# A change to a kernel

A Trainium2 kernel in raw Bass. Each change is traced through the code before it is run; then its result is given, and at the end why.

## The inputs

From the reference program:

~~~python
D_MODEL = 1024
BATCH = 1
SEQ = 256
DEPTH = 4
CHUNK = 64
QBLOCK = 128
ROPE_THETA = 10000.0
EPS = 1e-6
N_MIXERS = 3
N_A = (DEPTH + 2) // 3
N_B = (DEPTH + 1) // 3
N_C = DEPTH // 3
A_WIDTH = D_MODEL
CONV_WIDTH = 3
B_HEADS = 16
B_HEAD_DIM = 64
B_WIDTH = B_HEADS * B_HEAD_DIM
IDX_HEADS = 8
IDX_DIM = 64
IDX_ROPE_DIM = 32
TOPK_MAX = 256
B_IN_COLS = 4 * B_WIDTH + IDX_HEADS * IDX_DIM + IDX_DIM + IDX_HEADS
C_HEADS = 16
C_Q_LORA = 384
C_KV_LORA = 256
C_NOPE = 64
C_ROPE = 32
C_V = 64
C_QK = C_NOPE + C_ROPE
C_WIDTH = C_HEADS * C_V
C_IN_COLS = C_Q_LORA + C_KV_LORA + C_ROPE + C_WIDTH
DEPTH_2 = 2
N_MIXERS_2 = 2
EXPAND = 2
D_INNER = EXPAND * D_MODEL
POOL_WINDOWS = (2, 4, 8, 16)
N_POOL_GROUPS = len(POOL_WINDOWS)
POOL_GROUP_DIM = D_INNER // N_POOL_GROUPS
SB_HEADS = 16
SB_QK_DIM = 64
SB_V_DIM = D_INNER // SB_HEADS
SB_QK_WIDTH = SB_HEADS * SB_QK_DIM
Q_BLOCK = 128
RMS_EPS = 1e-6
N_POOL_LAYERS = (DEPTH_2 + 1) // 2
N_SB_LAYERS = DEPTH_2 // 2
def setup_inputs(seed=0):
    out = dict(first_inputs(seed))
    for name, value in second_inputs(seed + 1).items():
        if name != "x":
            out[name + "_2"] = value
    return out
def setup_inputs(seed=0):
    import zlib
    import numpy as np
    out = dict(_drawn_inputs(seed))
    spreads = {}
    factors = {'b_norm': 2.781,
     'b_q_norm': 8.0,
     'b_k_norm': 8.0,
     'c_norm': 8.0,
     'c_q_lat_norm': 8.0,
     'c_kv_lat_norm': 8.0,
     'c_q_norm': 8.0,
     'c_k_norm': 8.0,
     'norm_g_2': 4.042,
     'pool_scale_2': 7.192,
     'norm_f_2': 2.712}
    for name, (base, spread) in spreads.items():
        noise = np.random.default_rng([zlib.crc32(name.encode()), seed]).standard_normal(out[name].shape)
        drawn = base * np.exp(spread * noise) if base else spread * noise
        out[name] = __import__('jax').numpy.asarray(drawn.astype(out[name].dtype))
    for name, factor in factors.items():
        out[name] = (out[name] * factor).astype(out[name].dtype)
    return out
~~~

## The kernel

This version passes the check below. Parts that the changes do not touch are left out, as marked.

~~~python
from contextlib import ExitStack
import numpy as np
import concourse.bass as bass
from concourse import mybir
F32 = mybir.dt.float32
F32R = mybir.dt.float32r
I32 = mybir.dt.int32
ACT = mybir.ActivationFunctionType
ALU = mybir.AluOpType
ds = bass.ds
P = 128
D = 1024
T = 256
NK = D // P
NT = T // P
SLOT = 4096
EPS = 1e-6
NEG = -1.0e30
HIDDEN = -1.0e38
TAKEN = -3.0e38
TOPK = 64
HEADS = 16
W384 = 384
MAGIC = 12582912.0
TWO_PI = (6.28125, 0.0019350051879882812, float(np.float32(2 * np.pi - 6.28125 - 0.0019350051879882812)))
PI_SAFE = 3.1415925
A0, B0, C0, A1, P0, S0, END = 0, 10, 22, 36, 46, 62, 78
G_A, G_CW, G_CB, G_B, G_C, G_N2, G_NF = 0, 16, 64, 80, 88, 96, 112
G_QL, G_KVL, G_BQ, G_BK, G_CQ, G_CK, G_PS = 120, 123, 125, 126, 127, 128, 129
G_CK1 = 145
G_COLS = 146
C_ID, C_ONE, C_TRI, C_RB, C_RI, C_SEL1, C_SEL2, C_INV = 0, 128, 256, 384, 512, 640, 671, 701
C_COLS = 703
# ... lines 34 to 38 left out
    for col, block, half, used in ((C_RB, 64, 32, 64), (C_RI, 64, 16, 32)):
# ... lines 40 to 57 left out
    head_sel = np.repeat(np.eye(HEADS), 64, 1).astype(np.float32)
    return c, chunk, stick, count.reshape(1, 4 * T), head_sel
class Chain:
    def __init__(self, eng, sem):
        self.eng, self.sem, self.n, self.reg, self.per = eng, sem, 0, None, 0
    def value(self):
        return self.n if self.reg is None else self.reg * self.per + self.n
    def link(self, ins):
        self.n += 1
        ins.then_inc(self.sem, 1)
        self.eng.wait_ge(self.sem, self.value())
    def enter(self, reg, first, per):
        self.reg, self.per, self.n, self.start = reg, per, self.n - first * per, self.n
    def leave(self, trips):
        used = self.n + 0
        self.reg, self.n = None, self.start + trips * self.per
        return used
def build(nc, a, out):
    ctx = ExitStack()
    with ctx:
        base = [16512]
        def at(name, shape, dt, offset):
            return nc.alloc_sbuf_tensor_at(name, shape, dt, offset=offset)
        def put(name, shape, dt=F32):
            n = int(np.prod(shape[1:])) * 4
            offset = base[0]
            base[0] = (offset + n + 31) // 32 * 32
            return at(name, shape, dt, offset)
# ... lines 86 to 90 left out
        xh, xl = put("xh", [P, NK, T], F32R), put("xl", [P, NK, T], F32R)
        yh_at = base[0]
        yh, yl = put("yh", [P, NK, T], F32R), put("yl", [P, NK, T], F32R)
        sqx = at("sqx", [P, NK, T], F32, xh_at)
        sqy = at("sqy", [P, NK, T], F32, yh_at)
        arena_at = base[0]
        arena = put("arena", [P, 48, T])
        tile_bytes = 4 * T
        y2h = at("y2h", [P, NK, T], F32R, arena_at)
        y2l = at("y2l", [P, NK, T], F32R, arena_at + 8 * tile_bytes)
        pad = [at(f"pad{i}", [P, 4, T + 16], F32, arena_at + (16 + 5 * i) * tile_bytes) for i in range(3)]
        ph = at("ph", [P, 4, T], F32R, arena_at + 31 * tile_bytes)
        pl = at("pl", [P, 4, T], F32R, arena_at + 35 * tile_bytes)
        upad = at("upad", [P, T + 2], F32, arena_at + 18 * tile_bytes)
        xrow = at("xrow", [P, NT, D], F32, arena_at)
        grow = at("grow", [P, 2, P], F32, arena_at + 22 * tile_bytes)
        vB = at("vB", [P, NT, 1024], F32, arena_at + 16 * tile_bytes)
        vC = at("vC", [P, NT, 1024], F32, arena_at + 32 * tile_bytes)
        vS = at("vS", [P, NT, 2048], F32, arena_at + 16 * tile_bytes)
        score = at("score", [P, W384], F32, arena_at + 37 * tile_bytes)
        relu = [at(f"relu{i}", [P, W384], F32, arena_at + 37 * tile_bytes + 4 * W384 * (i + 1)) for i in range(2)]
        head_sel = at("head_sel", [HEADS, 64 * HEADS], F32, arena_at + 42 * tile_bytes)
        yrow = at("yrow", [P, NT, D], F32, arena_at + 16 * tile_bytes)
        count = at("count", [P, 4 * T], F32, arena_at + 43 * tile_bytes)
        cst = put("cst", [P, C_COLS])
        ident, ones, tri = (cst[:, c:c + P] for c in (C_ID, C_ONE, C_TRI))
        rotB, rotI = cst[:, C_RB:C_RB + P], cst[:, C_RI:C_RI + P]
        G = put("G", [P, G_COLS])
        table = put("table", [P, 4, T])
        mask = put("mask", [P, W384])
# ... lines 121 to 127 left out
        work = put("work", [P, 6, W384])
        ytmp = put("ytmp", [P, T])
        ropeA = work[:, 0:2, 0:T]
        assert base[0] <= 229344, base[0]
        acc = ctx.enter_context(nc.psum_tensor("acc", [P, 4, 512], F32))
        aux = ctx.enter_context(nc.psum_tensor("aux", [P, 4, 512], F32))
        sems = {}
        def sem(name):
            if name not in sems:
                sems[name] = ctx.enter_context(nc.semaphore(name))
            return sems[name]
# ... lines 139 to 142 left out
        def acc_tile(s, n):
            return acc[:, 2 * s + n // 2, (n % 2) * T:(n % 2) * T + T]
        def logit_buf(h):
            return work[:, (0, 1, 4)[h % 3], :], stat[:, h % 3, :]
        def aux_tile(n):
            return aux[:, n // 2, (n % 2) * T:(n % 2) * T + T]
# ... lines 149 to 156 left out
            shapes[first] = shapes[first + 1] = (4, 1024)
        for first in (P0 + 12, S0 + 12):
            for u in range(first, first + 4):
                shapes[u] = (4, 1024)
        def unit_shape(u):
            return shapes.get(u, (8, 512))
        def half_cut(u):
            k, c = unit_shape(u)
            return (k + 1) // 2 * c, k * c
        FILL = [(0, 0, 8), (1, 0, 8)] + [(f, 4 * half, 4) for f in range(2, 6) for half in range(2)]
        FILLED = (1, 2, 4, 6, 8, 10)
        def free_slot(eng, u):
            eng.wait_ge(lo_ready, 2 * u - 2)
        @block.sync
        def _(sp):
            def load(u, pieces):
                if u >= 2:
                    free_slot(sp, u)
                for dst, src in pieces:
                    sp.dma_start(dst, src).then_inc(landed[u % 2], 16)
            def slot(u, k, c):
                return raw[u % 2][:, 0:k * c].rearrange("p (k c) -> p k c", k=k)
            def rows(w, k0, k, c0, c):
                return w.rearrange("(k p) c -> p k c", p=P)[:, k0:k0 + k, c0:c0 + c]
            def plain(u, w, k0, c0):
                k, c = unit_shape(u)
                if k % 4 == 0:
                    cuts = [(i * k // 4, k // 4, 0, c) for i in range(4)]
                else:
                    cuts = [(0, k, i * c // 4, c // 4) for i in range(4)]
                load(u, [(slot(u, k, c)[:, ka:ka + kn, ca:ca + cn], rows(w, k0 + ka, kn, c0 + ca, cn))
                         for ka, kn, ca, cn in cuts])
            def conv_layer(u0, j):
                src = a["a_w_in"][j].rearrange("(k p) (s c) -> s p k c", p=P, s=4)
                def step(b, f, guard):
                    dst = slot(b, 8, 512)
                    if guard is not None:
                        sp.wait_ge(lo_ready, guard)
                    for s in range(4):
                        sp.dma_start(dst[:, :, s * P:s * P + P], src[s][:, :, ds(f * P, P)])\
                            .then_inc(landed[b], 16)
                if u0 == 0:
                    for b in range(2):
                        step(b, b, None)
                else:
                    for b in range(2):
                        step(b, b, 2 * (u0 + b) - 2)
                with sp.Fori(1, 4) as i:
                    for b in range(2):
                        step(b, i * 2 + b, i * 4 + 2 * (u0 + b) - 2)
                for h in range(2):
                    plain(u0 + 8 + h, a["a_w_out"][j], 4 * h, 0)
            sp.dma_start(cst[:, :], a["constants"]).then_inc(sem("cst_in"), 16)
            for t in range(NT):
                sp.dma_start(xrow[:, t, :], a["x"][0, t * P:(t + 1) * P, :]).then_inc(sem("x_in"), 16)
# ... lines 212 to 242 left out
                plain(S0 + 12 + h, a["sb_w_out_2"][0], 4 * h, 0)
            for t in range(NT):
                sp.wait_ge(sem("row_ready"), 2 * t + 2)
                sp.dma_start(out[0, t * P:(t + 1) * P, :], yrow[:, t, :]).then_inc(sem("stored"), 16)
            sp.wait_ge(sem("stored"), 16 * NT)
        @block.scalar
        def _(act):
            me = Chain(act, sem("act_chain"))
            A = nc.scalar.activation
            act.dma_start(table[:, 3, :].bitcast(I32), a["positions"].broadcast_to([P, T]))\
                .then_inc(sem("pos_in"), 16)
            act.dma_start(mask[:, :], a["chunk_mask"]).then_inc(sem("mask_in"), 16)
            act.dma_start(head_sel[:, :], a["head_sel"]).then_inc(sem("sel_in"), 16)
            act.wait_ge(sem("grow_clear"), 1)
            n = 0
            for col, name, c in ((G_A, "a_norm", 16), (G_CW, "a_conv_w", 48), (G_CB, "a_conv_b", 16),
                                 (G_B, "b_norm", 8), (G_C, "c_norm", 8), (G_N2, "norm_g_2", 16),
                                 (G_NF, "norm_f_2", 8), (G_QL, "c_q_lat_norm", 3), (G_KVL, "c_kv_lat_norm", 2)):
                act.dma_start(grow[col:col + c, 0, :], a[name].rearrange("(n c) -> n c", c=P))\
                    .then_inc(sem("grow_in"), 16)
            for half in range(2):
                act.dma_start(grow[G_BQ:G_BQ + 1, 0, 64 * half:64 * half + 64], a["b_q_norm"])\
                    .then_inc(sem("grow_in"), 16)
                act.dma_start(grow[G_BK:G_BK + 1, 0, 64 * half:64 * half + 64], a["b_k_norm"])\
                    .then_inc(sem("grow_in"), 16)
            act.dma_start(grow[G_CQ:G_CQ + 1, 0, 0:96], a["c_q_norm"]).then_inc(sem("grow_in"), 16)
            act.dma_start(grow[0:1, 1, 0:96], a["c_k_norm"]).then_inc(sem("grow_in"), 16)
            act.dma_start(grow[17:18, 1, 0:64], a["c_k_norm"][:, 0:64]).then_inc(sem("grow_in"), 16)
            act.dma_start(grow[1:17, 1, :], a["pool_scale_2"].rearrange("(n c) -> n c", c=P))\
                .then_inc(sem("grow_in"), 16)
            def split_half(b, lo, hi):
                A(whi[b][:, lo:hi], raw[b][:, lo:hi], ACT.Copy).then_inc(hi_ready, 1)
            def split(u, part=(0, 1)):
                cut, end = half_cut(u)
                if 0 in part:
                    act.wait_ge(landed[u % 2], 64 * (u // 2 + 1))
                    if u >= 2:
                        act.wait_ge(unit_done, u - 1)
                    split_half(u % 2, 0, cut)
                if 1 in part:
                    split_half(u % 2, cut, end)
            def renorm(m, gain):
                if gain is not None:
                    for n in range(NK):
                        act.wait_ge(sem("x_ready"), 4 * m + n // 2 + 1)
                        A(xh[:, n, :], xT[:, n, :], ACT.Copy, scale=G[:, gain + n:gain + n + 1])\
                            .then_inc(sem("xh_ready"), 1)
                for n in range(2):
                    act.wait_ge(sem("x_ready"), 4 * m + 2 * n + 2)
                    A(arena[:, 4 * n:4 * n + 4, :], xT[:, 4 * n:4 * n + 4, :], ACT.Square)\
                        .then_inc(sem("sq_ready"), 1)
            def root(m):
                act.wait_ge(sem("ms_ready"), m + 1)
                A(rT[:, 2:4], rT[:, 0:2], ACT.Sqrt).then_inc(sem("sd_ready"), 1)
            def y_high(count, dst, src):
                act.wait_ge(sem("y_ready"), count)
                A(dst, src, ACT.Copy).then_inc(sem("yh_ready"), 1)
            y_count = [0]
            def conv_layer(u0, m):
                cgS, zr, sz, yA = (arena[:, n, :] for n in (10, 12, 14, 17))
                def step(b, i, j, u):
                    act.wait_ge(unit_done, u + 1)
                    A(cgS, acc_tile(b, 1), ACT.Copy).then_inc(sem("cg_ready"), 1)
                    act.wait_ge(landed[b], i * 64 + 64 * (u0 // 2 + 2))
                    split_half(b, 0, SLOT // 2)
                    act.wait_ge(sem("zr_ready"), ky + j + 1)
                    A(sz, zr, ACT.Silu).then_inc(sem("sz_ready"), 1)
                    split_half(b, SLOT // 2, SLOT)
                    act.wait_ge(sem("y_ready"), y0 + j + 1)
                    A(yh[:, ds(j, 1), :], yA, ACT.Copy).then_inc(sem("yh_ready"), 1)
                y0 = y_count[0]
                ky = 0 if m == 0 else 8
                for b in range(2):
                    step(b, 0, b, u0 + b)
                with act.Fori(1, 4) as i:
                    for b in range(2):
                        step(b, i, i * 2 + b, i * 2 + (u0 + b))
                y_count[0] += 8
                split(u0 + 10)
# ... lines 322 to 327 left out
                act.wait_ge(sem("angle_ready"), n + 1)
# ... lines 329 to 334 left out
            def squares(dst, src, count):
                act.wait_ge(sem("qk_raw"), count)
                A(dst, src, ACT.Square).then_inc(sem("qk_sq"), 1)
            def head_root(count, buf):
                act.wait_ge(sem("hms_ready"), count)
                A(buf, buf, ACT.Sqrt).then_inc(sem("hsd_ready"), 1)
# ... lines 341 to 355 left out
            def values(v, u, n, s):
                act.wait_ge(unit_done, u + 1)
                for t in range(NT):
                    A(v[:, t, 512 * n:512 * n + 512], acc[:, 2 * s + t, :], ACT.Copy,
                      scale=rT[:, 4 + t:5 + t]).then_inc(sem("v_ready"), 1)
# ... lines 361 to 365 left out
            def silu(t, n, count):
                act.wait_ge(sem("z_raw"), count)
                A(arena[:, t:t + n, :], arena[:, t:t + n, :], ACT.Silu).then_inc(sem("z_ready"), 1)
# ... lines 369 to 474 left out
            for i in range(HEADS + 3):
# ... lines 476 to 490 left out
                    A(work[:, 4 + h % 2, :], work[:, h % 2, :], ACT.Exp).then_inc(sem("a_ready"), 1)
                if i in FILLED:
                    if f % 2:
                        silu(32 + 4 * (f // 2 + 1), 4, 9 + f // 2 + 1)
                        nc.scalar.preload_act_table_set("natural_log_exp_and_others")
                    split(S0 + 8 + f)
                if i >= 3:
                    h = i - 3
                    y_count[0] += 1
                    y_high(y_count[0], (yh if h < 8 else xh)[:, h % 8, :], ytmp[:, :])
            split(S0 + 14)
            split(S0 + 15)
            renorm(6, None)
            root(6)
            act.wait_ge(sem("rt_ready"), 7)
            for t in range(NT):
                for c in range(2):
                    act.wait_ge(sem("out_psum"), 2 * t + c + 1)
                    A(yrow[:, t, 512 * c:512 * c + 512], acc[:, 2 * t + c, :], ACT.Copy,
                      scale=rT[:, 4 + t:5 + t]).then_inc(sem("row_ready"), 1)
        @block.vector
        def _(dve):
            me = Chain(dve, sem("dve_chain"))
            V = nc.vector
            TT, TS, STT = V.tensor_tensor, V.tensor_scalar, V.scalar_tensor_tensor
            def split_half(b, lo, hi):
                TT(wlo[b][:, lo:hi], raw[b][:, lo:hi], whi[b][:, lo:hi].bitcast(F32), ALU.subtract)\
                    .then_inc(lo_ready, 1)
            def split(u):
                cut, end = half_cut(u)
                dve.wait_ge(hi_ready, 2 * u + 1)
                split_half(u % 2, 0, cut)
                dve.wait_ge(hi_ready, 2 * u + 2)
                split_half(u % 2, cut, end)
            def renorm(m, gain):
                if m == 0:
                    dve.wait_ge(sem("x_psum"), 1)
                for c in range(4):
                    if m:
                        if c < 3:
                            dve.wait_ge(sem("out_bank"), 3 * (m - 1) + c + 1)
                        else:
                            dve.wait_ge(unit_done, (A0, B0, C0, A1, P0, S0, END)[m])
                    dst = xT[:, 2 * c:2 * c + 2, :]
                    src = aux[:, c, :].rearrange("p (n t) -> p n t", n=2)
                    if m == 0:
                        V.tensor_copy(dst, src).then_inc(sem("x_ready"), 1)
                    else:
                        TT(dst, src, dst, ALU.add).then_inc(sem("x_ready"), 1)
                    if gain is None:
                        continue
                    for n in (2 * c, 2 * c + 1):
                        dve.wait_ge(sem("x_ready"), 4 * m + c + 1)
                        dve.wait_ge(sem("xh_ready"), 8 * m + n + 1)
                        STT(xl[:, n, :], xT[:, n, :], G[:, gain + n:gain + n + 1], xh[:, n, :].bitcast(F32),
                            ALU.mult, ALU.subtract).then_inc(sem("xl_ready"), 1)
            def newton(x, ms, t):
                me.link(TT(t, x, x, ALU.mult))
                me.link(STT(t, t, -0.5, ms, ALU.mult, ALU.mult))
                return STT(x, t, 1.5, x, ALU.add, ALU.mult)
            def factor(m, square=False, spread=True):
                dve.wait_ge(sem("ssq_done"), m + 1)
                TS(rT[:, 0:2], aux[:, 0, 0:2], 1.0 / D, EPS, ALU.mult, ALU.add).then_inc(sem("ms_ready"), 1)
                dve.wait_ge(sem("ms_ready"), m + 1)
                dve.wait_ge(sem("sd_ready"), m + 1)
                me.link(V.reciprocal(rT[:, 4:6], rT[:, 2:4]))
                newton(rT[:, 4:6], rT[:, 0:2], rT[:, 6:8]).then_inc(sem("rt_ready"), 1)
                if not spread:
                    return
                dve.wait_ge(sem("r_psum"), m + 1)
                me.link(V.tensor_copy(r[:, :], aux[:, 1, 0:T]))
                if square:
                    TT(r2[:, :], r[:, :], r[:, :], ALU.mult).then_inc(sem("r2_ready"), 1)
            def two(ap):
                return ap.rearrange("p (n t) -> p n t", n=2)
            rb = r[:, :].rearrange("p (n t) -> p n t", n=1).broadcast_to([P, 2, T])
            def take(u, t, name, scale=None, s=None):
                dve.wait_ge(unit_done, u + 1)
                for c in range(2):
                    src, dst = two(acc[:, 2 * (u % 2 if s is None else s) + c, :]), arena[:, t + 2 * c:t + 2 * c + 2, :]
                    if scale is None:
                        ins = TT(dst, src, rb, ALU.mult)
                    else:
                        ins = STT(dst, src, scale, rb, ALU.mult, ALU.mult)
                ins.then_inc(sem(name), 1)
            dve.wait_ge(sem("g_psum"), 1)
            me.link(V.tensor_copy(G[:, :], acc[:, 0, 0:G_COLS]))
            renorm(0, G_A)
            split(0)
            split(1)
            factor(0, square=True)
            def conv_layer(u0, j2, k):
                cgS, u0t, zr, bgr, sz, c1, g, yA = (arena[:, n, :] for n in (10, 11, 12, 13, 14, 15, 16, 17))
                w0 = G_CW + 24 * j2
                def col(n, j):
                    return G[:, ds(j + n, 1)]
                def step(b, j, u):
                    dve.wait_ge(unit_done, u + 1)
                    TT(zr, acc_tile(b, 3), r[:, :], ALU.mult).then_inc(sem("zr_ready"), 1)
                    dve.wait_ge(sem("cg_ready"), j + (8 * k + 1))
                    TT(u0t, cgS, acc_tile(b, 2), ALU.mult).then_inc(sem("u0_ready"), 1)
                    TT(bgr, acc_tile(b, 0), r[:, :], ALU.mult).then_inc(sem("acc_free"), 1)
                    dve.wait_ge(hi_ready, u * 2 + 5)
                    split_half(b, 0, SLOT // 2)
                    dve.wait_ge(sem("u_ready"), j + (8 * k + 1))
                    me.link(TS(c1, upad[:, 2:T + 2], col(w0 + 16, j), col(G_CB + 8 * j2, j), ALU.mult, ALU.add))
                    me.link(STT(c1, upad[:, 1:T + 1], col(w0 + 8, j), c1, ALU.mult, ALU.add))
                    me.link(STT(c1, upad[:, 0:T], col(w0, j), c1, ALU.mult, ALU.add))
                    dve.wait_ge(hi_ready, u * 2 + 6)
                    split_half(b, SLOT // 2, SLOT)
                    dve.wait_ge(sem("gate_ready"), j + (8 * k + 1))
                    TT(yA, c1, g, ALU.mult).then_inc(sem("y_ready"), 1)
                for b in range(2):
                    step(b, b, u0 + b)
                with dve.Fori(1, 4) as i:
                    me.enter(i, 1, 6)
                    for b in range(2):
                        step(b, i * 2 + b, i * 2 + (u0 + b))
                me.leave(3)
            conv_layer(A0, 0, 0)
            split(A0 + 10)
            dve.wait_ge(sem("pos_in"), 16)
            me.link(V.tensor_copy(arena[:, 0, :], table[:, 3, :].bitcast(I32)))
            for n in range(2):
                ang = arena[:, 1, :]
                me.link(TS(ang, arena[:, 0, :], cst[:, C_INV + n:C_INV + n + 1], None, ALU.mult))
                for s, quarter in ((0, 0.25), (1, 0.0)):
                    k_, w_ = arena[:, 2, :], work[:, 2 * n + s, 0:T]
                    me.link(TS(k_, ang, float(1 / (2 * np.pi)), quarter, ALU.mult, ALU.add))
                    me.link(TS(k_, k_, MAGIC, None, ALU.add))
                    me.link(TS(k_, k_, MAGIC, None, ALU.subtract))
                    me.link(STT(w_, k_, -TWO_PI[0], ang, ALU.mult, ALU.add))
                    me.link(STT(w_, k_, -TWO_PI[1], w_, ALU.mult, ALU.add))
                    me.link(STT(w_, k_, -TWO_PI[2], w_, ALU.mult, ALU.add))
                    if quarter:
                        me.link(TS(w_, w_, float(np.pi / 2), None, ALU.add))
                    TS(w_, w_, -PI_SAFE, PI_SAFE, ALU.max, ALU.min).then_inc(sem("angle_ready"), 1)
            renorm(1, G_B)
            split(B0 + 1)
            factor(1)
            take(B0, 32, "idx_raw")
            split(B0 + 2)
            u = B0 + 1
            dve.wait_ge(unit_done, u + 1)
            TT(arena[:, 36, :], acc_tile(1, 0), r[:, :], ALU.mult).then_inc(sem("idx_raw"), 1)
            for t in range(NT):
# ... lines 637 to 640 left out
            def rope_sin(rows, sin, b):
                n = rope_n[0]
                dve.wait_ge(sem("rot_psum"), n + 1)
                if n >= 2:
                    dve.wait_ge(sem("rope_done"), n - 1)
                TT(work[rows, 2 + n % 2, 0:T], aux[rows, 3, 0:T], sin[rows], ALU.mult)\
                    .then_inc(sem("sin_ready"), 1)
                rope_n[0] += 1
            ALL = slice(0, P)
# ... lines 650 to 671 left out
            def head_mean(count, buf, src, width):
                dve.wait_ge(sem("ssq_heads"), count)
                TS(buf, src, 1.0 / width, EPS, ALU.mult, ALU.add).then_inc(sem("hms_ready"), 1)
            def head_factor(n, sd, ms, t, src, width):
                dve.wait_ge(sem("hsd_ready"), n)
                me.link(V.reciprocal(sd, sd))
                me.link(TS(ms, src, 1.0 / width, EPS, ALU.mult, ALU.add))
                newton(sd, ms, t).then_inc(sem("hr_ready"), 1)
            head_mean(1, work[0:16, 4, 0:T], aux[0:16, 0, 0:T], 64)
            take(B0 + 4, 8, "qk_raw")
            split(B0 + 6)
            head_factor(1, work[0:16, 4, 0:T], r2[0:16, :], ytmp[0:16, :], aux[0:16, 0, 0:T], 64)
            def top64(lo, hi):
                s = score[:, lo:hi]
                me.link(STT(s, mask[:, lo:hi], HIDDEN / NEG, s, ALU.mult, ALU.add))
                for _ in range(TOPK // 8):
                    me.link(V.max(top8[:, :], s))
                    me.link(V.match_replace(s, top8[:, :], s, TAKEN))
                TS(pick[:, lo:hi], s, (HIDDEN + TAKEN) / 2, NEG, ALU.is_gt, ALU.mult).then_inc(sem("picked"), 1)
            top64(0, P)
            take(B0 + 5, 12, "qk_raw")
            split(B0 + 7)
            top64(P, W384)
            def norm_tile(n, tile, rows, gain):
                dve.wait_ge(sem("bc_psum"), n + 1)
                STT(tile, tile, G[rows, gain:gain + 1], aux[rows, 2, 0:T], ALU.mult, ALU.mult)\
                    .then_inc(sem("normed"), 1)
            def rope_group(tiles, rows, gain, sin, bc0, rot_rows):
                for i, tile in enumerate(tiles):
                    norm_tile(bc0 + i, tile, rows, gain)
                    if i:
                        rope_sin(rot_rows, sin, 0)
                rope_sin(rot_rows, sin, 0)
# ... lines 705 to 717 left out
            def gate(t, z0, bank, n):
                dve.wait_ge(sem("pv_done"), n)
                if gate_n[0]:
                    dve.wait_ge(sem("yl_ready"), gate_n[0])
                TT(ytmp[:, :], acc[:, bank, 0:T], arena[:, z0 + t, :], ALU.mult).then_inc(sem("y_ready"), 1)
                gate_n[0] += 1
            gate_n = [8]
# ... lines 725 to 785 left out
            def copy_heads(u, rows, t):
                dve.wait_ge(unit_done, u + 1)
                for c in range(2):
                    ins = V.tensor_copy(arena[rows, t + 2 * c:t + 2 * c + 2, :], two(acc[:, 2 * (u % 2) + c, :])[rows])
                ins.then_inc(sem("qk_raw"), 1)
# ... lines 791 to 833 left out
                    dve.wait_ge(sem("yl_ready"), 32 + g)
# ... lines 835 to 878 left out
            for i in range(HEADS + 3):
                if i < HEADS:
                    dve.wait_ge(sem("z_psum"), i + 1)
                    if i >= 2:
                        dve.wait_ge(sem("a_ready"), i - 1)
                    TT(work[:, i % 2, :], aux[:, i % 2, 0:W384], mask[:, :], ALU.add).then_inc(sem("zs_ready"), 1)
                if i in FILLED:
                    f = FILLED.index(i)
                    if f % 2:
                        take(S0 + 6 + f, 32 + 4 * (f // 2 + 1), "z_raw", s=1)
                if 1 <= i <= HEADS:
                    h = i - 1
                    dve.wait_ge(sem("ln_ready"), h + 1)
                    l = work[:, 2 + h % 2, :]
                    STT(l, work[:, h % 2, :], 0.0, l, ALU.max, ALU.add).then_inc(sem("sp_ready"), 1)
                    dve.wait_ge(sem("c_psum"), h + 1)
                    TT(work[:, h % 2, :], work[:, h % 2, :], aux[:, 2 + h % 2, 0:W384], ALU.subtract)\
# ... lines 896 to 898 left out
                if i >= 3:
                    h = i - 3
                    dve.wait_ge(sem("sb_pv"), h + 1)
                    dve.wait_ge(sem("z_ready"), 9 + h // 4)
                    dve.wait_ge(sem("yl_ready"), gate_n[0])
                    TT(ytmp[:, :], acc[:, h % 2, 0:T], arena[:, 32 + h, :], ALU.mult).then_inc(sem("y_ready"), 1)
                    gate_n[0] += 1
            split(S0 + 14)
            split(S0 + 15)
            renorm(6, None)
            for n in range(NK):
                dve.wait_ge(sem("x_ready"), 24 + n // 2 + 1)
                TS(arena[:, 8 + n, :], xT[:, n, :], G[:, G_NF + n:G_NF + n + 1], None, ALU.mult)\
                    .then_inc(sem("xg_ready"), 1)
            factor(6, spread=False)
        @block.gpsimd
        def _(pool):
            TT = nc.gpsimd.tensor_tensor
            me = Chain(pool, sem("pool_chain"))
            nc.gpsimd.memset(grow[:, :, :], 1.0).then_inc(sem("grow_clear"), 1)
            yl_n = [0]
            def y_low(dst, src, high):
                yl_n[0] += 1
                pool.wait_ge(sem("yh_ready"), yl_n[0])
                TT(dst, src, high.bitcast(F32), ALU.subtract).then_inc(sem("yl_ready"), 1)
            def conv_layer(k):
                cgS, u0t, zr, bgr, sz, c1, g, yA = (arena[:, n, :] for n in (10, 11, 12, 13, 14, 15, 16, 17))
                if k == 1:
                    pool.wait_ge(sem("x_ready"), 13)
                    pool.dma_start(count[:, :], a["counts"].broadcast_to([P, 4 * T])).then_inc(sem("count_in"), 16)
                me.link(nc.gpsimd.memset(upad[:, 0:2], 0.0))
                pool.wait_ge(sem("r2_ready"), k + 1)
                y0 = yl_n[0]
                with pool.Fori(0, 8) as j:
                    pool.wait_ge(sem("u0_ready"), j + (8 * k + 1))
                    TT(upad[:, 2:T + 2], u0t, r2[:, :], ALU.mult).then_inc(sem("u_ready"), 1)
                    pool.wait_ge(sem("acc_free"), j + (8 * k + 1))
                    pool.wait_ge(sem("sz_ready"), j + (8 * k + 1))
                    TT(g, bgr, sz, ALU.mult).then_inc(sem("gate_ready"), 1)
                    pool.wait_ge(sem("yh_ready"), j + (y0 + 1))
                    TT(yl[:, ds(j, 1), :], yA, yh[:, ds(j, 1), :].bitcast(F32), ALU.subtract)\
                        .then_inc(sem("yl_ready"), 1)
                yl_n[0] += 8
            conv_layer(0)
            rope_n = [0]
            def rope(tile, cos, rows, raw_sem, count):
                n = rope_n[0]
                pool.wait_ge(sem(raw_sem), count)
                if n >= 2:
                    pool.wait_ge(sem("rope_done"), n - 1)
                me.link(TT(ropeA[rows, n % 2, :], tile, cos[rows], ALU.mult))
                pool.wait_ge(sem("sin_ready"), n + 1)
                TT(tile, ropeA[rows, n % 2, :], work[rows, 2 + n % 2, 0:T], ALU.add).then_inc(sem("rope_done"), 1)
                rope_n[0] += 1
            ALL, K4, Q4 = slice(0, P), slice(64, 96), slice(0, 96)
            pool.wait_ge(sem("table_ready"), 4)
            for n in range(5):
                rope(arena[:, 32 + n, :], table[:, 2, :], ALL, "idx_raw", 1 if n < 4 else 2)
            for t in range(16):
                rope(arena[:, t, :], table[:, 0, :], ALL, "normed", t + 1)
            def attention_low():
                for t in range(NK):
                    y_low(yl[:, t, :], ytmp[:, :], yh[:, t, :])
            attention_low()
            rope(arena[K4, 39, :], table[:, 2, :], K4, "krg", 1)
            pool.wait_ge(sem("rope_done"), 22)
            nc.gpsimd.tensor_copy(arena[K4, 16:32, :], arena[K4, 39:40, :].broadcast_to([32, 16, T]))\
                .then_inc(sem("kr_spread"), 1)
# ... lines 967 to 969 left out
            conv_layer(1)
            pool.wait_ge(sem("x_ready"), 17)
            for i in range(3):
                ins = nc.gpsimd.memset(pad[i][:, :, 0:16], 0.0)
            ins.then_inc(sem("pad_clear"), 1)
            mid = slice(16, 16 + T)
            for g in range(4):
                pool.wait_ge(sem("ph_ready"), g + 1)
                TT(pl[:, :, :], pad[2][:, :, mid], ph[:, :, :].bitcast(F32), ALU.subtract).then_inc(sem("pl_ready"), 1)
                rows = slice(4 * (g % 2), 4 * (g % 2) + 4)
                hi, lo = (yh, yl) if g < 2 else (y2h, y2l)
                y_low(lo[:, rows, :], pad[1][:, :, mid], hi[:, rows, :])
            pool.dma_start(mask[:, :], a["stick_mask"]).then_inc(sem("stick_in"), 16)
            for h in range(HEADS):
                hi, lo = (yh, yl) if h < 8 else (xh, xl)
                y_low(lo[:, h % 8, :], ytmp[:, :], hi[:, h % 8, :])
            pool.wait_ge(sem("stick_in"), 16)
        @block.tensor
        def _(pe):
            def mm(out_, lhsT, rhs, start, stop=False):
                return nc.tensor.matmul(out_, lhsT, rhs, start=start, stop=stop, skip_group_check=True)
            def three(out_, wh, wl, h, l, start):
                mm(out_, wh, h, start)
                mm(out_, wh, l, False)
                return mm(out_, wl, h, False)
            def w_view(u, k, c):
                return (whi[u % 2][:, 0:k * c].rearrange("p (k c) -> p k c", k=k),
                        wlo[u % 2][:, 0:k * c].rearrange("p (k c) -> p k c", k=k))
            def unit(u, tiles, h, l, before=None, k0=0, first=True, part=None):
                K, C = unit_shape(u)
# ... lines 1000 to 1013 left out
            def in_tiles(s):
                return [(acc_tile(s, n), P * n, P) for n in range(4)]
            def x_wait(m, extra=None):
                def before(k):
                    pe.wait_ge(sem("xl_ready"), 8 * m + k + 1)
                    if k == 6:
                        square_sums(m)
                return before
            def square_sums(m):
                pe.wait_ge(sem("sq_ready"), 2 * m + 2)
                pe.wait_ge(sem("x_ready"), 4 * m + 4)
                for t in range(NT):
                    for n in range(NK):
                        ins = mm(aux[:, 0, t:t + 1], arena[:, n, t * P:t * P + P], ones[:, 0:1],
                                 n == 0 and t == 0)
                ins.then_inc(sem("ssq_done"), 1)
            def spread(m):
                pe.wait_ge(sem("rt_ready"), m + 1)
                for t in range(NT):
                    ins = mm(aux[:, 1, t * P:t * P + P], rT[:, 4 + t:5 + t].broadcast_to([P, P]), ident, True)
                ins.then_inc(sem("r_psum"), 1)
            def out_unit(u, k0, h, l, wait, first):
                unit(u, [(aux_tile(n), P * n, P) for n in range(NK)], h, l, wait, k0=k0, first=first)
            def last_out_unit(u, k0, h, l, before):
                wh, wl = w_view(u, 4, 1024)
                pe.wait_ge(lo_ready, 2 * u + 2)
                before()
                for n in range(NK):
                    c = slice(P * n, P * n + P)
                    for k in range(4):
                        ins = three(aux_tile(n), wh[:, k, c], wl[:, k, c], h[:, k0 + k, :], l[:, k0 + k, :], False)
                    if n % 2 and n < NK - 1:
                        ins.then_inc(sem("out_bank"), 1)
                ins.then_inc(unit_done, 1)
            pe.wait_ge(sem("cst_in"), 16)
            pe.wait_ge(sem("grow_in"), 16 * 17)
            nc.tensor.transpose(acc[:, 0, 0:P], grow[:, 0, :], ident)
            nc.tensor.transpose(acc[:, 0, P:P + 18], grow[0:18, 1, :], ident[0:18, 0:18]).then_inc(sem("g_psum"), 1)
            pe.wait_ge(sem("x_in"), 32)
            for n in range(NK):
                for t in range(NT):
                    ins = nc.tensor.transpose(aux_tile(n)[:, t * P:t * P + P], xrow[:, t, n * P:n * P + P], ident)
            ins.then_inc(sem("x_psum"), 1)
            def out_pair(u, y0):
                out_unit(u, 0, yh, yl, lambda kt: pe.wait_ge(sem("yl_ready"), y0 + kt + 1), True)
                last_out_unit(u + 1, 4, yh, yl, lambda: pe.wait_ge(sem("yl_ready"), y0 + 8))
            def conv_layer(u0, m, k, y0):
                for b in range(2):
                    unit(u0 + b, in_tiles(b), xh, xl, x_wait(m) if b == 0 else None)
                    if b == 0:
                        spread(m)
                whv, wlv = zip(*(w_view(b, 8, 512) for b in range(2)))
                with pe.Fori(1, 4) as i:
                    for b in range(2):
                        pe.wait_ge(sem("acc_free"), i * 2 + (8 * k + b - 1))
                        for kt in range(8):
                            if kt in (0, 4):
                                pe.wait_ge(lo_ready, i * 4 + (2 * (u0 + b) + 1 + kt // 4))
                            for n in range(4):
                                ins = three(acc_tile(b, n), whv[b][:, kt, P * n:P * n + P],
                                            wlv[b][:, kt, P * n:P * n + P], xh[:, kt, :], xl[:, kt, :],
                                            kt == 0 and n % 2 == 0)
                        ins.then_inc(unit_done, 1)
                out_pair(u0 + 8, y0)
            conv_layer(A0, 0, 0, 0)
            unit(B0, in_tiles(0), xh, xl, x_wait(1))
            spread(1)
            u = B0 + 1
# ... lines 1082 to 1092 left out
            def rotate(tile, rot, rows, out_rows, wait, count):
                n = rot_n[0]
                pe.wait_ge(sem(wait), count)
                if n:
                    pe.wait_ge(sem("sin_ready"), n)
                mm(aux[0:out_rows, 3, 0:T], rot[rows, 0:out_rows], tile, True).then_inc(sem("rot_psum"), 1)
                rot_n[0] += 1
            ALL, K4, Q4 = slice(0, P), slice(64, 96), slice(0, 96)
            def taken(name, count):
                pe.wait_ge(sem(name), count)
# ... lines 1103 to 1118 left out
            def head_sums(dst, tiles, count, sel, lo, start, step, last=True):
                pe.wait_ge(sem("qk_sq"), count)
                for i, (tile, rows) in enumerate(tiles):
                    s = cst[rows, sel + lo - step * i:sel + lo - step * i + 16]
                    ins = mm(dst, s, tile, start and i == 0)
                return ins
# ... lines 1125 to 1129 left out
            def v_unit(u, s, k0=0, kn=8):
                wh, wl = w_view(u, 8, 512)
                for k in range(k0, k0 + kn):
                    if k in (0, 4):
                        pe.wait_ge(lo_ready, 2 * u + 1 + k // 4)
                    for t in range(NT):
                        tok = slice(t * P, t * P + P)
                        ins = three(acc[:, 2 * s + t, :], xh[:, k, tok], xl[:, k, tok], wh[:, k, :],
                                    wl[:, k, :], k == 0)
                if k0 + kn == 8:
                    ins.then_inc(unit_done, 1)
# ... lines 1141 to 1145 left out
            def spread_heads(factors, h, heads, m):
                n = bc_n[0]
                if n:
                    pe.wait_ge(sem("normed"), n)
                sel = ident[0:16, h:h + 1].broadcast_to([16, m]) if heads == 1 else head_sel[:, 64 * h:64 * h + P]
                mm(aux[0:m, 2, 0:T], sel, factors, True).then_inc(sem("bc_psum"), 1)
                bc_n[0] += 1
            def rope_group(tiles, factors, heads, rot, rows, m, first):
                for i, (h, tile) in enumerate(tiles):
                    spread_heads(factors, h, heads, m)
                    if i:
                        rotate(tiles[i - 1][1], rot, rows, m, "normed", first + i)
                rotate(tiles[-1][1], rot, rows, m, "normed", first + len(tiles))
            pe.wait_ge(sem("sel_in"), 16)
            def b_group(t0, buf):
                rope_group([(2 * (t % 8), arena[:, t, :]) for t in range(t0, t0 + 4)], work[0:16, buf, 0:T], 2,
                           rotB, ALL, P, t0)
# ... lines 1163 to 1200 left out
            def pair(t0):
                return lambda h: arena[64 * (h % 2):64 * (h % 2) + 64, t0 + h // 2, :]
# ... lines 1203 to 1220 left out
            def lat_wait(k0):
                return lambda k: pe.wait_ge(sem("latl_ready"), k0 + k + 1)
# ... lines 1223 to 1229 left out
            def sums_c(n):
                ins = head_sums(aux[0:16, 0, 0:T], [(sqx[Q4, 4 * (n % 2) + i, :], Q4) for i in range(4)],
                                4 + n + 1, C_SEL1, 15 - 4 * n, n == 0, 1)
                ins.then_inc(sem("ssq_heads"), 1)
            def k_sums_c(n):
                K64 = slice(0, 64)
                if n == 0:
                    pe.wait_ge(sem("kr_sq"), 1)
                    mm(aux[0:16, 0, T:2 * T], ones[K4, 0:16], work[K4, 5, 0:T], True).then_inc(sem("ssq_heads"), 1)
                ins = head_sums(aux[0:16, 0, T:2 * T], [(sqx[K64, 4 * (n % 2) + i, :], K64) for i in range(4)],
                                8 + n + 1, C_SEL1, 15 - 4 * n, False, 1)
                ins.then_inc(sem("ssq_heads"), 1)
# ... lines 1242 to 1304 left out
            for h in range(3):
                src = (yh, yl) if h < 2 else (y2h, y2l)
                out_unit(P0 + 12 + h, 4 * (h % 2), *src,
                         lambda kt, h=h: pe.wait_ge(sem("yl_ready"), 32 + h + 1), h == 0)
            last_out_unit(P0 + 15, 4, y2h, y2l, lambda: pe.wait_ge(sem("yl_ready"), 36))
            unit(S0, in_tiles(0), xh, xl, x_wait(5))
            spread(5)
            unit(S0 + 1, in_tiles(1), xh, xl)
# ... lines 1313 to 1349 left out
                    h = i - 2
                    pe.wait_ge(sem("a_ready"), h + 1)
                    pe.wait_ge(sem("v_ready"), 8 + 2 * (h // 4 + 1))
                    if h >= 2:
                        pe.wait_ge(sem("y_ready"), 36 + h - 1)
                    o, w = acc[:, h % 2, :], work[:, 4 + h % 2, :]
                    mm(o[:, 0:T], vS[:, 0, P * h:P * h + P], w[:, 0:T], True)
                    mm(o[:, P:T], vS[:, 1, P * h:P * h + P], w[:, T:W384], False).then_inc(sem("sb_pv"), 1)
            for h in range(3):
                src = (yh, yl) if h < 2 else (xh, xl)
                out_unit(S0 + 12 + h, 4 * (h % 2), *src,
                         lambda kt, h=h: pe.wait_ge(sem("yl_ready"), 36 + 4 * h + kt + 1), h == 0)
            last_out_unit(S0 + 15, 4, xh, xl, lambda: pe.wait_ge(sem("yl_ready"), 52))
            square_sums(6)
            pe.wait_ge(sem("y_ready"), 52)
            for t in range(NT):
                for c in range(2):
                    for n in range(4 * c, 4 * c + 4):
                        pe.wait_ge(sem("xg_ready"), n + 1)
                        ins = nc.tensor.transpose(acc[:, 2 * t + c, (n % 4) * P:(n % 4) * P + P],
                                                  arena[:, 8 + n, t * P:t * P + P], ident)
                    ins.then_inc(sem("out_psum"), 1)
_INS = ["x", "positions", "a_norm", "a_w_in", "a_conv_w", "a_conv_b", "a_w_out", "b_norm", "b_w_in", "b_q_norm",
# ... lines 1373 to 1375 left out
_FLAT = ["a_norm", "a_conv_w", "a_conv_b", "b_norm", "c_norm", "c_q_lat_norm", "c_kv_lat_norm", "norm_g_2",
         "pool_scale_2", "norm_f_2"]
def kernel(**inputs):
# ... lines 1379 to 1386 left out
    a = {name: nc.dram_tensor("in_" + name, v.shape, mybir.dt.from_np(v.dtype), kind="ExternalInput").ap()
         for name, v in arrays.items()}
    out = nc.dram_tensor("out", (1, T, D), F32, kind="ExternalOutput").ap()
# ... lines 1390 to 1393 left out
~~~

## The check

Each version is built for the chip and then run in the instruction-level simulator with its race detector on. The run must end, and the outputs must be finite and agree with the reference within bounds. A version can fail by a data race, a semaphore race, a deadlock, NaN or inf, wrong values, a read of memory that it has not written, or a refusal by the build. The simulator fills memory that was never written with NaN and refuses most reads of bytes that still belong to an earlier tile.

## Change 1, to the kernel above

~~~diff
--- before.py
+++ after.py
@@ -98,6 +98,8 @@
         tile_bytes = 4 * T
         y2h = at("y2h", [P, NK, T], F32R, arena_at)
         y2l = at("y2l", [P, NK, T], F32R, arena_at + 8 * tile_bytes)
+        ySh = at("ySh", [P, NK, T], F32R, arena_at + 32 * tile_bytes)
+        ySl = [at(f"ySl{i}", [P, 4, T], F32R, arena_at + 8 * i * tile_bytes) for i in range(2)]
         pad = [at(f"pad{i}", [P, 4, T + 16], F32, arena_at + (16 + 5 * i) * tile_bytes) for i in range(3)]
         ph = at("ph", [P, 4, T], F32R, arena_at + 31 * tile_bytes)
         pl = at("pl", [P, 4, T], F32R, arena_at + 35 * tile_bytes)
@@ -163,8 +165,8 @@
         def half_cut(u):
             k, c = unit_shape(u)
             return (k + 1) // 2 * c, k * c
-        FILL = [(0, 0, 8), (1, 0, 8)] + [(f, 4 * half, 4) for f in range(2, 6) for half in range(2)]
-        FILLED = (1, 2, 4, 6, 8, 10)
+        FILL = [(f, 4 * half, 4) for f in range(6) for half in range(2)]
+        FILLED = (2, 4, 6, 8, 10, 12)
         def free_slot(eng, u):
             eng.wait_ge(lo_ready, 2 * u - 2)
         @block.sync
@@ -249,10 +251,6 @@
         def _(act):
             me = Chain(act, sem("act_chain"))
             A = nc.scalar.activation
-            act.dma_start(table[:, 3, :].bitcast(I32), a["positions"].broadcast_to([P, T]))\
-                .then_inc(sem("pos_in"), 16)
-            act.dma_start(mask[:, :], a["chunk_mask"]).then_inc(sem("mask_in"), 16)
-            act.dma_start(head_sel[:, :], a["head_sel"]).then_inc(sem("sel_in"), 16)
             act.wait_ge(sem("grow_clear"), 1)
             n = 0
             for col, name, c in ((G_A, "a_norm", 16), (G_CW, "a_conv_w", 48), (G_CB, "a_conv_b", 16),
@@ -497,7 +495,7 @@
                 if i >= 3:
                     h = i - 3
                     y_count[0] += 1
-                    y_high(y_count[0], (yh if h < 8 else xh)[:, h % 8, :], ytmp[:, :])
+                    y_high(y_count[0], (yh if h < 8 else ySh)[:, h % 8, :], ytmp[:, :])
             split(S0 + 14)
             split(S0 + 15)
             renorm(6, None)
@@ -573,10 +571,10 @@
                     else:
                         ins = STT(dst, src, scale, rb, ALU.mult, ALU.mult)
                 ins.then_inc(sem(name), 1)
+            split(0)
             dve.wait_ge(sem("g_psum"), 1)
             me.link(V.tensor_copy(G[:, :], acc[:, 0, 0:G_COLS]))
             renorm(0, G_A)
-            split(0)
             split(1)
             factor(0, square=True)
             def conv_layer(u0, j2, k):
@@ -609,22 +607,6 @@
                 me.leave(3)
             conv_layer(A0, 0, 0)
             split(A0 + 10)
-            dve.wait_ge(sem("pos_in"), 16)
-            me.link(V.tensor_copy(arena[:, 0, :], table[:, 3, :].bitcast(I32)))
-            for n in range(2):
-                ang = arena[:, 1, :]
-                me.link(TS(ang, arena[:, 0, :], cst[:, C_INV + n:C_INV + n + 1], None, ALU.mult))
-                for s, quarter in ((0, 0.25), (1, 0.0)):
-                    k_, w_ = arena[:, 2, :], work[:, 2 * n + s, 0:T]
-                    me.link(TS(k_, ang, float(1 / (2 * np.pi)), quarter, ALU.mult, ALU.add))
-                    me.link(TS(k_, k_, MAGIC, None, ALU.add))
-                    me.link(TS(k_, k_, MAGIC, None, ALU.subtract))
-                    me.link(STT(w_, k_, -TWO_PI[0], ang, ALU.mult, ALU.add))
-                    me.link(STT(w_, k_, -TWO_PI[1], w_, ALU.mult, ALU.add))
-                    me.link(STT(w_, k_, -TWO_PI[2], w_, ALU.mult, ALU.add))
-                    if quarter:
-                        me.link(TS(w_, w_, float(np.pi / 2), None, ALU.add))
-                    TS(w_, w_, -PI_SAFE, PI_SAFE, ALU.max, ALU.min).then_inc(sem("angle_ready"), 1)
             renorm(1, G_B)
             split(B0 + 1)
             factor(1)
@@ -688,6 +670,7 @@
                     me.link(V.max(top8[:, :], s))
                     me.link(V.match_replace(s, top8[:, :], s, TAKEN))
                 TS(pick[:, lo:hi], s, (HIDDEN + TAKEN) / 2, NEG, ALU.is_gt, ALU.mult).then_inc(sem("picked"), 1)
+            dve.wait_ge(sem("mask_in"), 16)
             top64(0, P)
             take(B0 + 5, 12, "qk_raw")
             split(B0 + 7)
@@ -913,9 +896,13 @@
             factor(6, spread=False)
         @block.gpsimd
         def _(pool):
-            TT = nc.gpsimd.tensor_tensor
+            TT, TS = nc.gpsimd.tensor_tensor, nc.gpsimd.tensor_scalar
             me = Chain(pool, sem("pool_chain"))
             nc.gpsimd.memset(grow[:, :, :], 1.0).then_inc(sem("grow_clear"), 1)
+            pool.dma_start(table[:, 3, :].bitcast(I32), a["positions"].broadcast_to([P, T]))\
+                .then_inc(sem("pos_in"), 16)
+            pool.dma_start(mask[:, :], a["chunk_mask"]).then_inc(sem("mask_in"), 16)
+            pool.dma_start(head_sel[:, :], a["head_sel"]).then_inc(sem("sel_in"), 16)
             yl_n = [0]
             def y_low(dst, src, high):
                 yl_n[0] += 1
@@ -939,6 +926,25 @@
                     TT(yl[:, ds(j, 1), :], yA, yh[:, ds(j, 1), :].bitcast(F32), ALU.subtract)\
                         .then_inc(sem("yl_ready"), 1)
                 yl_n[0] += 8
+            pool.wait_ge(sem("pos_in"), 16)
+            pool.wait_ge(sem("cst_in"), 16)
+            me.link(nc.gpsimd.tensor_copy(arena[:, 24, :], table[:, 3, :].bitcast(I32)))
+            for n in range(2):
+                ang = arena[:, 25, :]
+                me.link(TS(ang, arena[:, 24, :], cst[:, C_INV + n:C_INV + n + 1], None, ALU.mult))
+                for s, quarter in ((0, 0.25), (1, 0.0)):
+                    k_, w_ = arena[:, 26, :], work[:, 2 * n + s, 0:T]
+                    me.link(TS(k_, ang, float(1 / (2 * np.pi)), quarter, ALU.mult, ALU.add))
+                    me.link(TS(k_, k_, MAGIC, None, ALU.add))
+                    me.link(TS(k_, k_, MAGIC, None, ALU.subtract))
+                    src, part_ = ang, arena[:, 27, :]
+                    for part in TWO_PI:
+                        me.link(TS(part_, k_, -part, None, ALU.mult))
+                        me.link(TT(w_, src, part_, ALU.add))
+                        src = w_
+                    if quarter:
+                        me.link(TS(w_, w_, float(np.pi / 2), None, ALU.add))
+                    TS(w_, w_, -PI_SAFE, PI_SAFE, ALU.max, ALU.min).then_inc(sem("angle_ready"), 1)
             conv_layer(0)
             rope_n = [0]
             def rope(tile, cos, rows, raw_sem, count):
@@ -981,8 +987,8 @@
                 y_low(lo[:, rows, :], pad[1][:, :, mid], hi[:, rows, :])
             pool.dma_start(mask[:, :], a["stick_mask"]).then_inc(sem("stick_in"), 16)
             for h in range(HEADS):
-                hi, lo = (yh, yl) if h < 8 else (xh, xl)
-                y_low(lo[:, h % 8, :], ytmp[:, :], hi[:, h % 8, :])
+                hi, lo = (yh[:, h], yl[:, h]) if h < 8 else (ySh[:, h - 8], ySl[h // 4 - 2][:, h % 4])
+                y_low(lo, ytmp[:, :], hi)
             pool.wait_ge(sem("stick_in"), 16)
         @block.tensor
         def _(pe):
@@ -1046,14 +1052,14 @@
                         ins.then_inc(sem("out_bank"), 1)
                 ins.then_inc(unit_done, 1)
             pe.wait_ge(sem("cst_in"), 16)
-            pe.wait_ge(sem("grow_in"), 16 * 17)
-            nc.tensor.transpose(acc[:, 0, 0:P], grow[:, 0, :], ident)
-            nc.tensor.transpose(acc[:, 0, P:P + 18], grow[0:18, 1, :], ident[0:18, 0:18]).then_inc(sem("g_psum"), 1)
             pe.wait_ge(sem("x_in"), 32)
             for n in range(NK):
                 for t in range(NT):
                     ins = nc.tensor.transpose(aux_tile(n)[:, t * P:t * P + P], xrow[:, t, n * P:n * P + P], ident)
             ins.then_inc(sem("x_psum"), 1)
+            pe.wait_ge(sem("grow_in"), 16 * 17)
+            nc.tensor.transpose(acc[:, 0, 0:P], grow[:, 0, :], ident)
+            nc.tensor.transpose(acc[:, 0, P:P + 18], grow[0:18, 1, :], ident[0:18, 0:18]).then_inc(sem("g_psum"), 1)
             def out_pair(u, y0):
                 out_unit(u, 0, yh, yl, lambda kt: pe.wait_ge(sem("yl_ready"), y0 + kt + 1), True)
                 last_out_unit(u + 1, 4, yh, yl, lambda: pe.wait_ge(sem("yl_ready"), y0 + 8))
@@ -1356,10 +1362,10 @@
                     mm(o[:, 0:T], vS[:, 0, P * h:P * h + P], w[:, 0:T], True)
                     mm(o[:, P:T], vS[:, 1, P * h:P * h + P], w[:, T:W384], False).then_inc(sem("sb_pv"), 1)
             for h in range(3):
-                src = (yh, yl) if h < 2 else (xh, xl)
-                out_unit(S0 + 12 + h, 4 * (h % 2), *src,
+                hi, lo = (yh[:, 4 * h:4 * h + 4], yl[:, 4 * h:4 * h + 4]) if h < 2 else (ySh[:, 0:4], ySl[0])
+                out_unit(S0 + 12 + h, 0, hi, lo,
                          lambda kt, h=h: pe.wait_ge(sem("yl_ready"), 36 + 4 * h + kt + 1), h == 0)
-            last_out_unit(S0 + 15, 4, xh, xl, lambda: pe.wait_ge(sem("yl_ready"), 52))
+            last_out_unit(S0 + 15, 0, ySh[:, 4:8], ySl[1], lambda: pe.wait_ge(sem("yl_ready"), 52))
             square_sums(6)
             pe.wait_ge(sem("y_ready"), 52)
             for t in range(NT):
~~~

### Trace

1. Hunks in order.
- New aliases: `ySh` on arena tiles 32-39, `ySl[0]` on tiles 0-3, `ySl[1]` on tiles 8-11.
- `FILL` becomes 12 half units; `FILLED` becomes (2,4,6,8,10,12).
- ScalarE loses the DMAs for `pos_in`, `mask_in`, `sel_in`.
- ScalarE `y_high` for h≥8 writes `ySh`, not `xh`.
- VectorE `split(0)` moves ahead of the `g_psum` wait.
- VectorE angle block removed, with its `pos_in` wait.
- VectorE waits `mask_in` before `top64(0, P)`.
- GpSimd gains `TS` and the three DMAs.
- GpSimd angle block added: tiles 24-27, `work[:, 0:4, 0:T]`, `angle_ready`.
- GpSimd `y_low` for h≥8 uses `ySh`, `ySl`.
- TensorE `grow` transposes move after the x transposes.
- TensorE output units read `ySh`/`ySl` with k0=0.

2. Start-up cycle? VectorE `split(0)` waits `hi_ready` 1 and 2, given by ScalarE's `split(0)`. That call is left out, so its place against ScalarE's `renorm(0)` (needs `x_ready` from VectorE) is not printed. On TensorE, `g_psum` needs `grow_in` 272, from ScalarE DMAs gated only by `grow_clear`, GpSimd's first instruction. No printed cycle. The transposes write `aux` and then `acc` bank 0; VectorE reads these only after `g_psum` and `x_psum`.

3. Angle block operands. All are SBUF fp32 or int32, none PSUM, so GpSimd may touch them. Bytes: `grow` starts at tile 22 and spans 2×128×4 = 1024 B, tile 22 only. `xrow` covers tiles 0-7, `upad` tile 18 plus 8 B, conv tiles 10-17. Tiles 24-27 are free at the start. `table[:, 3]` is read after `pos_in` 16, `cst` after `cst_in` 16. Every op except the last `TS` per angle is chained with `me.link`; the next op after that `TS` writes `k_` or `ang`, which the final `TS` does not touch. `work` rows are 2n+s = 0..3, each distinct. The splitting of the STT into TS then TT keeps the same fp32 steps. ScalarE later overwrites `table` only after `angle_ready`, which follows the linked copy out of `table[:, 3]`.

4. Moved DMAs. `head_sel` (tile 42 on) is read after `pe.wait_ge(sem("sel_in"), 16)`. `mask` is read in `top64` after the new wait. Same dtype on both sides through the bitcast, so no cast is involved.

5. FILL schedule. TensorE's loop that consumes `FILL` is left out. By the tables, unit S0+6+f has halves at entries 2f and 2f+1, and FILLED[f] = 2f+2 is the trip after the second half. The old tables obey the same rule: f=0 entry 0, FILLED 1; f=2 entries 2,3, FILLED 4; f=5 entries 8,9, FILLED 10. The new ones are consistent with it. Odd f give z: `take` at i=4, 8, 12 into tiles 36-39, 40-43, 44-47. The gate for h needs `z_ready` 9+h//4: h=4 at i=7 needs the silu from i=4; h=8 at i=11 the one from i=8; h=12 at i=15 the one from i=12. Each producer comes earlier. `v_ready` 8+2(h//4+1): h=4 at TensorE trip 6 needs f=0 values from i=2; h=8 at trip 10, f=2 from i=6; h=12 at trip 14, f=4 from i=10. No deadlock from these counts.

6. `xh` lifetime explains the new buffers: f=5 reads `xh` through trip 11, while h=8's `y_high` comes at i=11. With `ySh` that clash is gone.

7. `ySh` against z tiles. h=8..15 write tiles 32..39 at i=11..18. Those tiles hold z for heads 0..7, read by VectorE's gate `arena[:, 32 + h, :]` at i=3..10. ScalarE's write for h=8 waits `y_ready` = count 36+9, signalled by the gate of head 8. Head 0's gate gave count 37 on the same semaphore earlier, so the read is complete. The `take` and silu into 36-39 (i=4) precede head 4's gate through `z_ready` 10. Tiles 40-47, still needed for heads 8-15, are not touched. Ordered.

8. `ySl` against earlier contents of tiles 0-3 and 8-11. `vS` is 2×2048×4 = 16 tiles, 16-31, so tiles 0-15 hold q and k; with `pair(t0)`, tile t0+h//2 serves heads 2t, 2t+1. Tiles 0-3 serve heads 0-7, tiles 8-11 likewise. GpSimd writes `ySl[0][:, 0]` for h=8 after `yh_ready` 45, which follows `y_ready` 45, which follows `sb_pv` 9. The logit matmuls of heads 0-7 come earlier on TensorE, and the Trainium skill (TensorE: Matmul & The Clock Gate) states that matmuls finish in program order; each also reached VectorE through `z_psum`. `ySl[1]` starts at h=12, later still. The q/k placement itself sits in left-out lines; the offsets 0 and 8 match that layout. Closed by the `sb_pv` wait.

9. Later writers of tiles 0-3: ScalarE `renorm(6, None)` writes squares into tiles 0-3 after `x_ready` 26. TensorE reads `ySl[0]` in unit S0+14. `x_ready` 25 needs `out_bank` from `last_out_unit(S0+15)`, whose matmuls follow those of S0+14. Ordered.

10. Later writers of tiles 8-11. VectorE after `renorm(6, None)` writes `arena[:, 8 + n, :]` for n=0..7. TensorE reads `ySl[1]` in every n of `last_out_unit(S0 + 15, ...)`, up to the last matmul. Could n=0 write tile 8 early? Its explicit wait is only `x_ready` 25. But the whole `renorm(6)` precedes it in VectorE's stream, and c=3 executes `dve.wait_ge(unit_done, END)`, with END=78 given by the last matmul of unit 77 = S0+15. That wait blocks the stream before any `TS` into tile 8 is issued. Closed. `yrow` (tiles 16-23) does not overlap the new buffers.

11. Readers under the new names. Unit S0+14 reads `ySh[:, 0:4]`, `ySl[0]` with waits `yl_ready` 45..48, heads 8..11 in order. The last unit waits for 52, head 15. `ySl[h // 4 - 2][:, h % 4]`: h=8 gives [0][0], h=12 gives [1][0], h=15 gives [1][3]. `ySh[:, h - 8]` matches ScalarE's `h % 8`. Slices with k0=0 replace k0=`4 * (h % 2)` on the full tensor: h=1 gives rows 4-7 as before. The body of `unit` is left out; `last_out_unit` indexes `h[:, k0 + k, :]`, correct for the slices. Each byte is written under its name before the read. F32R outputs from ScalarE and GpSimd have the same form as `yh`/`yl`; the aliases add no space.

12. `work` rows 0-1 (`ropeA`): GpSimd's first `rope` follows `table_ready` 4, after ScalarE has read the angles. Rows 2-3 are written by VectorE `rope_sin` after `rot_psum`. Formerly VectorE wrote the angles itself, yet ScalarE's reads needed the same cross-engine link; the rotate's wait is left out. `rope_sin` reads `sin` from `table`, so it must already follow the table. No new exposure is printed.

13. Weighing. No printed fault was found. Open points lie in left-out lines: ScalarE's first `split(0)`, the FILL consumer, and GpSimd acceptance of the two-op `TS` forms, on which the Trainium skill does not say. The riskiest new access is `ySl[1]` on tiles 8-11, closed by `dve.wait_ge(unit_done, ...END)` in `renorm(6)`. The version is expected to pass.

Verdict before the run: it passes the check (chance of passing: 66 in 100).

### Result

The version passed the check.

## Why change 1 passed

A near version failed with a data race:

~~~text
RaceCondition: Single-core race (core 0)
READ(cst_85) without proper synchronization with prior op WRITE(cst_85) that updates cst_in to 16, but this READ only waited on cst_in >= 0. The prior op is SDMA packets on HWDGE queue of SP (qSPDynamicHW) engines 0,1,2,3,4,5,6,7,8,9,10,11,12,13,14,15 (#0 on engine 0).
Prior Instruction I-101 :  SP DMACopy out=[dt.float32@cst_85_set:[[703, 128], [1, 703]]] in=[dt.float32@in_constants_set:[[703, 128], [1, 703]]] queue=qSPDynamicHW mode=Copy oob_is_err=True cce_op=AluOpType.bypass single_packet=False ant_dge_precooked=True  update:S[cst_in]+=16
[cut]
~~~

From that version to this one:

~~~diff
--- before.py
+++ after.py
@@ -671,4 +671,5 @@
                     me.link(V.match_replace(s, top8[:, :], s, TAKEN))
                 TS(pick[:, lo:hi], s, (HIDDEN + TAKEN) / 2, NEG, ALU.is_gt, ALU.mult).then_inc(sem("picked"), 1)
+            dve.wait_ge(sem("mask_in"), 16)
             top64(0, P)
             take(B0 + 5, 12, "qk_raw")
@@ -927,4 +928,5 @@
                 yl_n[0] += 8
             pool.wait_ge(sem("pos_in"), 16)
+            pool.wait_ge(sem("cst_in"), 16)
             me.link(nc.gpsimd.tensor_copy(arena[:, 24, :], table[:, 3, :].bitcast(I32)))
             for n in range(2):
~~~

The easiest place to break was the angle block's move from VectorE to GpSimd. It reads `cst[:, C_INV + n:C_INV + n + 1]` as a pointer scalar, and `cst` is filled by `sp.dma_start(cst[:, :], a["constants"]).then_inc(sem("cst_in"), 16)`.

On VectorE the block carried no `cst_in` wait. It was covered by a chain: TensorE ran `pe.wait_ge(sem("cst_in"), 16)` before signalling `g_psum`, and VectorE waited on `g_psum` long before the block. On GpSimd the block runs ahead of `conv_layer(0)`. Before it stand only the memset, three DMA issues and the `pos_in` wait, and none of these follows the SP load.

The near version lacked `pool.wait_ge(sem("cst_in"), 16)`. Its message reports a read of `cst_85` that waited on `cst_in >= 0` against I-101, the SP copy of `in_constants`. The reader is cut from the message; the added wait stands in GpSimd's stream, where the first read of `cst` after it is `TS(ang, ...)`.

The rule comes from the Trainium skill, "DMA: Bandwidth & Descriptors": a DMA's data has landed only once its full increment of 16 has arrived. Here no wait orders the `positions` load, issued by GpSimd, behind the `cst` load, issued by SP. So `pos_in` reaching 16 says nothing about `cst`. The added wait closes this. The other line that differs, `dve.wait_ge(sem("mask_in"), 16)`, guards `mask` and does not bear on `cst`; the printed message does not report it.

The second risk, `ySl[1]` on tiles 8-11 against the `xg_ready` writes, is closed by the `unit_done` wait for END = 78 in `renorm(6, None)`; a version without that wait was not run.

On a chip. No chip run of this version is shown, and a pass in the simulator leaves that open.

The trace in hindsight. Step 3 decided it by finding `cst` read after `cst_in` 16, though step 13 ranked `ySl[1]` as the riskier access. Step 3 is false in "the next op after that `TS` writes `k_` or `ang`" for the last angle: after n=1, s=1 the next op is the memset of `upad[:, 0:2]`, tile 18, also untouched by that `TS`. Steps 2, 5, 8, 11 and 12 rested on left-out lines: ScalarE's first `split(0)`, the `FILL` consumer, the q/k layout, `unit`, the rotate's wait. The pass settles these for the simulator, and the build accepted the GpSimd two-op `TS`.

To carry over. When a block moves to another engine in raw Bass, list every DMA-loaded buffer it reads, pointer scalars included, and check that the new engine reaches each load's full count of 16. Waits inherited through the old engine's earlier semaphores do not move with the block.
